# A change to a kernel

A Trainium2 kernel in raw Bass. Each change is traced through the code before it is run; then its result is given, and at the end why.

## The inputs

From the reference program:

~~~python
D_MODEL = 1024
BATCH = 1
SEQ = 512
DEPTH = 2
CHUNK = 64
Q_BLOCK = 128
EPS = 1e-6
NEG_INF = -1e30
MLA_HEADS = 8
QK_NOPE = 64
QK_ROPE = 32
V_HEAD = 64
Q_LORA = 256
KV_LORA = 128
ROPE_THETA = 10000.0
MLA_WIDTH = MLA_HEADS * V_HEAD
POOL_WINDOWS = (2, 4, 8, 16)
POOL_GROUPS = 4
POOL_GROUP_DIM = 64
POOL_WIDTH = POOL_GROUPS * POOL_GROUP_DIM
POOL_MAX_WIN = 16
SGU_BLOCK = 128
SGU_GROUPS = 4
SGU_GROUP_DIM = 64
SGU_WIDTH = SGU_GROUPS * SGU_GROUP_DIM
CONV_K = 3
CONV_WIDTH = 256
N_BRANCH = 4
D_FF = ((8 * D_MODEL + 3 * 256 - 1) // (3 * 256)) * 256
IN_SIZES = (Q_LORA, KV_LORA, QK_ROPE, POOL_WIDTH, SGU_WIDTH, SGU_WIDTH,
            CONV_WIDTH, CONV_WIDTH, CONV_WIDTH, N_BRANCH * D_MODEL)
IN_WIDTH = sum(IN_SIZES)
N_A = DEPTH // 2
N_B = DEPTH - N_A
LEFT_CHUNKS = 8
BAND = (LEFT_CHUNKS + 1) * CHUNK
PAD = LEFT_CHUNKS * CHUNK
D_RNN = D_MODEL
LRU_BLOCKS = 8
LRU_BW = D_RNN // LRU_BLOCKS
CONV_W = 4
LRU_C = 8.0
N_HEADS = 16
HEAD_DIM = D_MODEL // N_HEADS
def setup_inputs(seed=0):
    out = dict(first_inputs(seed))
    for name, value in second_inputs(seed + 1).items():
        if name != "x":
            out[name + "_2"] = value
    return out
def setup_inputs(seed=0):
    import zlib
    import numpy as np
    out = dict(_drawn_inputs(seed))
    spreads = {}
    factors = {'g_cq': 6.738,
     'g_ckv': 4.102,
     'a_norm_2': 4.298,
     'a_conv_b_2': 3.94,
     'a_b_gate_2': 8.0,
     'kv_norm_2': 8.0,
     'k_norm_2': 8.0,
     'b_norm_2': 8.0,
     'b_q_norm_2': 8.0,
     'b_rel_bias_2': 8.0}
    for name, (base, spread) in spreads.items():
        noise = np.random.default_rng([zlib.crc32(name.encode()), seed]).standard_normal(out[name].shape)
        drawn = base * np.exp(spread * noise) if base else spread * noise
        out[name] = __import__('jax').numpy.asarray(drawn.astype(out[name].dtype))
    for name, factor in factors.items():
        out[name] = (out[name] * factor).astype(out[name].dtype)
    return out
~~~

## The kernel

This version passes the check below. Parts that the changes do not touch are left out, as marked.

~~~python
import concourse.bass as bass
from concourse import mybir
from contextlib import ExitStack
F32 = mybir.dt.float32
F32R = mybir.dt.float32r
ALU = mybir.AluOpType
ACT = mybir.ActivationFunctionType
AX = mybir.AxisListType
P = 128
S = 512
D = 1024
DT = D // P
# ... lines 13 to 19 stand in the diff
WSLOTS = 4
AHEAD = 2
L1 = 2
H1, NOPE, ROPE, VH = 8, 64, 32, 64
QK = NOPE + ROPE
FT = 22
CHUNKS = (8, 8, 6)
# ... lines 27 to 33 stand in the diff
U_AIN, U_AGATE, U_AOUT = 16, 2, DT
U_MLP = QUARTERS * 2 * DT
U_K, U_V, U_Q, U_O = DT, 8, DT, DT
U_SECOND = U_AIN + U_AGATE + U_AOUT + U_MLP + U_K + U_V + U_Q + U_O + U_MLP
NU = L1 * U_LAYER + U_SECOND
B2 = L1 * U_LAYER
_names = []
for _l in range(L1):
    _names += [(f"pre_mix{_l}", 8), (f"cq{_l}", 2), (f"ckv{_l}", 1), (f"pool_scale{_l}", 2), (f"conv{_l}", 6),
               (f"post_mix{_l}", 8), (f"pre_ffn{_l}", 8), (f"post_ffn{_l}", 8)]
_names += [("a_norm", 8), ("a_conv", 32), ("a_conv_b", 8), ("a_bg", 16), ("a_lam", 8), ("kv_norm", 8),
           ("k_norm", 1), ("b_norm", 8), ("q_norm", 1), ("mlp0", 8), ("mlp1", 8), ("inv_win", 2), ("eps", 1)]
# ... lines 46 to 49 left out
NORMS = {}
_base, _pbase = 0, 0
for _n, _t, _pe in [x for l in range(L1) for x in ((f"pre_mix{l}", 8, l > 0), (f"cq{l}", 2, False), (f"ckv{l}", 1, False),
# ... lines 53 to 55 left out
    NORMS[_n] = (len(NORMS), _base, _pbase, _t, _pe)
# ... lines 57 to 60 left out
SPLIT, SRC, _at, _src = {}, {}, 0, 0
for _n, _t, _v in [x for l in range(L1) for x in ((f"pre_mix{l}", 8, 0), (f"cq{l}", 2, 0), (f"ckv{l}", 1, 1), (f"pool{l}", 2, 0),
# ... lines 63 to 66 left out
    SPLIT[_n], SRC[_n] = _at, _src
# ... lines 68 to 70 left out
def build(nc, xT, w_all, vecs, cossin, win_fix, pool_w, sgu_wT, sgu_b, sgu_g, bias2, outT):
# ... lines 72 to 80 left out
    KB = 1024
# ... lines 82 to 110 left out
    ZW = 4224
    SA = at("SA", [P, 2, 528], F32, o3 + 12 * KB + ZW)
    SB = at("SB", [P, 2, 528], F32, o3 + 12 * KB + 2 * ZW)
# ... lines 114 to 131 left out
    SQ = at("SQ", [P, 2, S], F32, og + 2 * KB)
# ... lines 133 to 140 left out
    poolw = at("poolw", [P, 2, 64], F32, room(512))
    sguw = at("sguw", [P, 4, P], F32, oy)
    sgub = at("sgub", [P, 2, P], F32, oy + 2 * KB)
    sgug = at("sgug", [P, 256], F32, oy + 3 * KB)
    st = at("st", [P, 2, 16], F32, room(128))
# ... lines 146 to 148 left out
    vnT = at("vnT", [P, 4, 256], F32, o3 + 12 * KB)
    ctx = ExitStack()
    with ctx:
        ps = ctx.enter_context(nc.psum_tensor("ps", [P, 8, S], F32))
# ... lines 153 to 155 left out
        w_hi_ready, w_lo_ready, w_used, unit_out = sem("w_hi_ready"), sem("w_lo_ready"), sem("w_used"), sem("unit_out")
# ... lines 157 to 160 left out
        layer_loaded = sem("layer_loaded")
# ... lines 162 to 165 left out
        sq_ready, sq_added, ssum_ready, std_ready = sem("sq_ready"), sem("sq_added"), sem("ssum_ready"), sem("std_ready")
        src_ready = sem("src_ready")
        hi_ready = sem("hi_ready")
        lo_ready = sem("lo_ready")
        chain = sem("chain")
        a_chain = sem("a_chain")
        part_mm, out_free = sem("part_mm"), sem("out_free")
        br_mm, br_act, br_vec = sem("br_mm"), sem("br_act"), sem("br_vec")
# ... lines 174 to 189 left out
        def v(name, k=0, n=1):
            return V[:, VCOL[name] + k:VCOL[name] + k + n]
# ... lines 192 to 202 left out
            c = (2 * w[0] if s else 0) + e0 * w[s]
            return probs2[:, u % 4, c:c + n * w[s]]
        def kept_pair(u, s):
            return kept(u, s, 0, 2).rearrange("p (e c) -> p e c", e=2)
        def of_tiles(t, m, u):
            y = t[:, m, :].rearrange("p (q c) -> p q c", c=P)
            return y[:, 0:4:3, :] if u % 2 == 0 else y[:, 1:3, :]
        attended2 = ps[:, 7, 0:2 * P].rearrange("p (q c) -> p q c", c=P)
        def first_units(l):
            u = l * U_LAYER
# ... lines 213 to 219 stand in the diff
        def slot_outs(h):
            o = 6 + 9 * h
            return dict(g=(o + (8 if h < H1 - 1 else 6), o, o + 1, o + 2), y=(o + 3, o + 4, o + 5), q=o + 6, k=o + 7)
        YA0 = N_OUT1 - DT
        def turned1(h):
            return probs if h % 2 else probsT
        def bank(o):
            return 4 + (o + 3) % 4
        def part(l, h, n):
            return N_PART * l + 1 + 3 * h + n + 1
# ... lines 230 to 259 left out
        def _(eng):
# ... lines 261 to 289 left out
            for h in range(H2):
                g = 2 * H1 + h
                eng.wait_ge(inv_ready, h + 1)
                for n in range(4):
                    o = kept(h, n // 2, n % 2)
                    i = nc.gpsimd.tensor_scalar(o, o, st[:, g % 2, 12 + n:13 + n], None, ALU.mult)
# ... lines 296 to 302 left out
        def _(act):
# ... lines 304 to 308 left out
            def tick(u, c=None):
                split_weights(u + AHEAD, (u if c is None else c) + AHEAD)
            def norm_tile(name, src, ready, k, split, dst):
                n, b, pb, t, on_pe = NORMS[name]
# ... lines 313 to 316 left out
                if on_pe:
                    if k >= 2:
                        act.wait_ge(sq_summed, pb // 8 * 7 + k - 1)
                    nc.scalar.activation(SQ[:, k % 2, :], src(k), ACT.Square).then_inc(sqp_ready, 1)
                else:
                    if b + k >= 2:
                        act.wait_ge(sq_added, b + k - 1)
                    nc.scalar.activation(SQ[:, (b + k) % 2, :], src(k), ACT.Square).then_inc(sq_ready, 1)
                if split:
                    nc.scalar.activation(dst(k), src(k), ACT.Copy, scale=v(name, k)).then_inc(hi_ready, 1)
            def norm(name, src, ready, d, split=None, dst=None, meanwhile=None, by_token=False, after=None):
                n, b, pb, t, on_pe = NORMS[name]
# ... lines 329 to 333 left out
            def norm_root(name, d, meanwhile=None, by_token=False):
                n, b, pb, t, on_pe = NORMS[name]
# ... lines 336 to 340 left out
                if by_token:
                    nc.scalar.activation(st[:, 1, 8:12], ps[:, 7, 0:4], ACT.Sqrt, bias=v("eps"), scale=1.0 / d).then_inc(std_ready, 1)
                    return
                nc.scalar.activation(SQ[:, 0 if on_pe else (b + t) % 2, :], ps[:, 7, :], ACT.Sqrt, bias=v("eps"), scale=1.0 / d).then_inc(std_ready, 1)
# ... lines 345 to 358 left out
            def exps(g):
                act.wait_ge(max_ready, g + 1)
                for n in range(4):
                    o = kept(g - 2 * H1, n // 2, n % 2)
                    i = nc.scalar.activation(o, o, ACT.Exp, bias=st[:, g % 2, n:n + 1], scale=1.0, accum_out=st[:, g % 2, 4 + n:5 + n])
# ... lines 364 to 392 left out
            def slot(l, h):
# ... lines 394 to 403 left out
                for j in range(4):
                    w = P * (j + 1)
                    i = nc.scalar.activation(probs[:, off:off + w], score(j, 0, w), ACT.Exp, bias=st[:, g % 2, j:j + 1],
                                             scale=QK ** -0.5, accum_out=st[:, g % 2, 4 + j:5 + j])
# ... lines 408 to 432 left out
            for l in range(L1):
                U = first_units(l)
                if l:
                    act.wait_ge(w_used, U["win"])
                    act.wait_ge(lo_ready, SPLIT[f"conv{l - 1}"] + 2)
                for dst, src in ((poolw, pool_w), (sguw, sgu_wT), (sgub, sgu_b), (sgug, sgu_g)):
                    act.dma_start(dst[:], src[l]).then_inc(layer_loaded, 16)
                ready = x_loaded if l == 0 else (x_done, XDONE[f"post_ffn{l - 1}"])
                if l == 0:
                    split_weights(0, 0)
                norm(f"pre_mix{l}", lambda k: X[:, k, :], ready, D, True, H_dst, (lambda: [split_weights(u, u) for u in range(1, AHEAD)]) if l == 0 else None,
                     after=lambda k: tick(U["win"] + 1) if l and k == 3 else None)
                w0 = U["win"]
                for u in range(w0 + 2 if l else w0, w0 + 4):
                    tick(u)
                norm(f"cq{l}", lambda k: A[:, k, :], (unit_out, w0), 256, True, lambda k: C_hi[:, k, :], lambda: tick(w0 + 4))
                act.wait_ge(cq_root, l + 1)
                norm(f"ckv{l}", lambda k: A[:, 2 + k, :], (unit_out, w0 + 2), 128, meanwhile=lambda: (tick(w0 + 5), tick(w0 + 6)))
                split_src(f"ckv{l}", 1, lambda k: C_hi[:, 2, :], xs(0))
# ... lines 452 to 472 stand in the diff
                    nc.scalar.activation(Y_hi[:, 6 + k, :], XS[:, k, :], ACT.Copy).then_inc(hi_ready, 1)
                for u in range(w0 + 14, w0 + U_IN):
                    tick(u)
                for h in range(H1):
                    slot(l, h)
                gate(l, H1 - 1, 0)
                for q in range(U_YA):
                    tick(U["ya"] + q)
                    if q:
                        merge_hi(l, 2 * q - 1)
# ... lines 483 to 485 left out
                def post_square(name, u0, k):
                    norm_tile(name, lambda k: Dn[:, k, :], (unit_out, u0), k, None, None)
                def post_root(p, name, u):
# ... lines 489 to 491 left out
                    nc.scalar.activation(RS2[:].rearrange("p (j d) -> p j d", d=P), st[:, 0, 8:12, None].to_broadcast([P, 4, P]), ACT.Copy).then_inc(post_row, 1)
# ... lines 493 to 517 left out
                if l == 0:
# ... lines 519 to 521 left out
                    nc.scalar.activation(sp[:, 16:24], sp[:, 8:16], ACT.Ln, bias=1.0).then_inc(lru_act, 1)
# ... lines 523 to 529 left out
            def gates(q):
# ... lines 531 to 534 left out
                for n in (2 * q, 2 * q + 1):
                    b = 4 + 2 * (n % 2)
                    nc.scalar.activation(lru_r[:, n, :], ps[:, b, :], ACT.Sigmoid, bias=v("a_bg", 2 * n))
                    i = nc.scalar.activation(lru_i[:, n, :], ps[:, b + 1, :], ACT.Sigmoid, bias=v("a_bg", 2 * n + 1))
                i.then_inc(lru_sig, 1)
            def tap(k):
                act.wait_ge(unit_out, U_REC[k] + 1)
                nc.scalar.activation(rec[:, k, :], recp[:, k, 3:515], ACT.Identity, bias=v("a_conv_b", k), scale=v("a_conv", 24 + k)).then_inc(rec_tap, 1)
            def tanh(ns):
                act.wait_ge(lru_sig, max(ns) // 2 + 1)
                for n in ns:
                    nc.scalar.activation(lru_t[:, n, :], lru_r[:, n, :], ACT.Tanh, scale=sp[:, 32 + n:33 + n]).then_inc(lru_tanh, 1)
            def decay(ns):
                act.wait_ge(lru_tanh, max(ns) + 1)
                for n in ns:
                    nc.scalar.activation(lru_r[:, n, :], lru_r[:, n, :], ACT.Exp, scale=sp[:, 24 + n:25 + n]).then_inc(lru_exp, 1)
            def square(ns):
                for n in ns:
# ... lines 553 to 555 left out
                    nc.scalar.activation(lru_u[:, n % 4, :], lru_r[:, n, :], ACT.Square).then_inc(lru_sq, 1)
            def sqrt(ns):
                for n in ns:
                    act.wait_ge(lru_sum, n + 1)
                    nc.scalar.activation(lru_t[:, n, :], lru_t[:, n, :], ACT.Sqrt).then_inc(lru_root, 1)
# ... lines 561 to 653 left out
            def head_raw(i, u, dst, scale):
# ... lines 655 to 657 left out
                nc.scalar.activation(SQ[:, i % 2, :], ps[:, u % 4, :], ACT.Square)
                nc.scalar.activation(dst, ps[:, u % 4, :], ACT.Copy, scale=scale).then_inc(hn_sq, 1)
            def head_root(i):
                act.wait_ge(hn_mean, i + 1)
                nc.scalar.activation(hn[:, 1, :], hn[:, 0, :], ACT.Sqrt).then_inc(hn_root, 1)
# ... lines 663 to 667 left out
            act.wait_ge(sq_added, NORMS["mlp1"][1])
# ... lines 669 to 677 left out
            for u in range(UVV + 1, UVV + 8):
                tick(u)
                if u >= UVV + 5:
                    for k in range(2 * (u - UVV - 5), 2 * (u - UVV - 5) + 2):
                        act.wait_ge(w_used, u)
                        nc.scalar.activation(H_hi[:, k, :], X[:, k, :], ACT.Copy, scale=v("b_norm", k)).then_inc(hi_ready, 1)
            act.wait_ge(w_used, UVV + 8)
            for k in (6, 7):
                nc.scalar.activation(H_hi[:, k, :], X[:, k, :], ACT.Copy, scale=v("b_norm", k)).then_inc(hi_ready, 1)
# ... lines 687 to 704 left out
        def _(pe):
            MM = nc.tensor.matmul
            def three(out, wh, wl, xh, xl, start, stop):
                MM(out, wh, xh, start=start, stop=False)
                MM(out, wh, xl, start=False, stop=False)
                return MM(out, wl, xh, start=False, stop=stop)
            def unit(u, c, out, xh, xl, tiles, free, ready=None, squares=None, step=1, made=lo_ready):
                pe.wait_ge(w_lo_ready, u + 1)
                if free is not None:
                    pe.wait_ge(unit_out, free)
                s = c % WSLOTS
                for k in range(tiles):
                    if squares:
                        squares(k)
                    if ready is not None:
                        pe.wait_ge(made, ready + (step * (k + 1)))
                    m = three(out, w_hi[:, s, k * P:(k + 1) * P], w_lo[:, s, k * P:(k + 1) * P], xh(k), xl(k), k == 0, k == tiles - 1)
                m.then_inc(w_used, 1)
            def together(u0, n, xh, xl, ready, squares, wide=5):
                pe.wait_ge(w_lo_ready, u0 + n)
                pe.wait_ge(unit_out, u0 + n - 4)
# ... lines 726 to 728 left out
                def tile(k):
                    if squares:
                        squares(k)
                    pe.wait_ge(lo_ready, ready + k + 1)
# ... lines 733 to 742 left out
            Hh, Hl = (lambda k: H_hi[:, k, :]), (lambda k: H_lo[:, k, :])
            Yh, Yl = (lambda k: Y_hi[:, k, :]), (lambda k: Y_lo[:, k, :])
            Mh, Ml = (lambda k: M_hi[:, k, :]), (lambda k: M_lo[:, k, :])
            def gemm(u0, n, xh, xl, tiles=8):
                for u in range(u0, u0 + n):
                    unit(u, u, ps[:, u % 4, :], xh, xl, tiles, u - 3 if u >= 4 else None)
            def square_sum(name):
                n, b, pb, t, on_pe = NORMS[name]
                def one(k):
                    if k == 0:
                        pe.wait_ge(std_ready, n)
                    pe.wait_ge(sqp_ready, pb + k + 1)
                    MM(ps[:, 7, :], ones[:], SQ[:, k % 2, :], start=k == 0, stop=k == t - 1).then_inc(sq_summed if k < t - 1 else ssum_ready, 1)
                return one
            def norm(name):
                n, b, pb, t, on_pe = NORMS[name]
# ... lines 759 to 763 left out
                if n:
                    pe.wait_ge(std_ready, n)
                MM(ps[:, 7, :], ones[:], ACC[:], start=True, stop=True).then_inc(ssum_ready, 1)
            def post_norm(p, name):
                n, b, pb, t, on_pe = NORMS[name]
                pe.wait_ge(sq_added, b + t)
                pe.wait_ge(std_ready, n)
                for j in range(4):
                    m = MM(ps[:, 7, j:j + 1], ACC[:, j * P:(j + 1) * P], ones[:, 0:1], start=True, stop=True)
# ... lines 773 to 784 left out
            def values(h):
                o = 0
                for i in range(4):
                    n = S - i * P
                    for e in range(2):
                        m = MM(ps[64 * e:64 * e + 64, 3, i * P:S], V1[:, i, (h + e) * 64:(h + e + 1) * 64], turned1(e)[:, o:o + n], start=i == 0, stop=i == 3)
                    o += n
                m.then_inc(pv_done, 2)
            def scores(u):
# ... lines 794 to 798 left out
                for s, j in enumerate(tiles_of(u)):
                    for e in range(2):
                        r = slice(64 * e, 64 * e + 64)
                        if u == 0 and s == 1 and e == 1:
                            pe.wait_ge(hn_sq, 16)
                        i = MM(ps[:, 2 * s + e, S - w[s]:S], Q1[r, m, j * P:(j + 1) * P], K1[r, m, 0:w[s]], start=True, stop=True)
# ... lines 805 to 814 left out
            def values_pair(u):
                big, small = tiles_of(u)
                o = 0
                for i in range(big + 1):
                    c0 = 0 if i <= small else P
                    n = 2 * P - c0
                    for e in range(2):
                        h = 2 * (u // 2) + e
                        m = MM(ps[64 * e:64 * e + 64, 7, c0:2 * P], V2[:, i, h * 64:(h + 1) * 64], probsT2[:, u % 2, 5 * P * e + o:5 * P * e + o + n],
# ... lines 824 to 826 left out
            def attention(g0, units):
                def valued(g):
                    u = g - g0
                    pe.wait_ge(pt_a, g + 1)
                    if u:
                        pe.wait_ge(lo_ready, SPLIT["att2"] + u)
# ... lines 833 to 849 left out
                    if o:
                        freed(l, free)
                    for n, k in enumerate(tiles):
                        c0 = c + n * P
                        m = three(ps[:, bank(out), :], w_hi[:, s, c0:c0 + P], w_lo[:, s, c0:c0 + P], C_hi[:, k, :], C_lo[:, k, :], n == 0, n == len(tiles) - 1)
                    m.then_inc(w_used if c else part_mm, 1)
            def slot(l, h):
                U, O, g = slot_units(l, h), slot_outs(h), l * H1 + h
                s0 = N_OUT1 * l
                if h:
                    pe.wait_ge(out_free, s0 + O["g"][1] - 1)
# ... lines 861 to 867 stand in the diff
                def gate(b):
                    freed(l, O["g"][b])
                    unit(U["g"][b], U["g"][b], ps[:, bank(O["g"][b]), :], Hh, Hl, 8, None)
                for b in (1, 2, 3):
                    gate(b)
                pe.wait_ge(p_ready, g + 1)
                turn(lambda j: probs[:, P * j * (j + 1) // 2:P * (j + 1) * (j + 2) // 2], (0, 1, 2, 2), t_done)
                u = U["bcd"]
                pe.wait_ge(w_lo_ready, u + 1)
                if h == 0:
                    pe.wait_ge(lo_ready, SPLIT[f"conv{l}"] + 2)
# ... lines 879 to 887 left out
                if h % 2:
                    pe.wait_ge(pt_a, g + 1)
                    pe.wait_ge(pt_v, g + 1)
                    if h > 1:
                        pe.wait_ge(lo_ready, SPLIT[f"att{l}"] + h // 2)
                    values(h - 1)
                gate(0)
            def attended(l):
                for q in range(U_YA):
                    u = first_units(l)["ya"] + q
                    pe.wait_ge(w_lo_ready, u + 1)
                    for e in range(2):
                        o = YA0 + 2 * q + e
                        freed(l, o)
                        for k in range(4):
                            if q == 0 and e == 0:
                                pe.wait_ge(lo_ready, SPLIT[f"att{l}"] + k + 1)
# ... lines 905 to 908 left out
            for l in range(L1):
                U = first_units(l)
                w0 = U["win"]
                if l:
                    together(w0, 3, Hh, Hl, SPLIT[f"pre_mix{l}"], square_sum(f"pre_mix{l}"))
                    gemm(w0 + 3, 2, Hh, Hl)
                else:
                    unit(w0, w0, ps[:, w0 % 4, :], Hh, Hl, 8, None, SPLIT[f"pre_mix{l}"])
                    norm("pre_mix0")
                    gemm(w0 + 1, 4, Hh, Hl)
                norm(f"cq{l}")
# ... lines 920 to 940 stand in the diff
                    for n in range(4):
# ... lines 942 to 951 stand in the diff
                for i in range(4):
                    t = slice(i * P, (i + 1) * P)
                    o = ps[:, bank(2 + i), :]
                    MM(o, C_hi[:, 2, t], w_hi[:, u % 4, 0:S], start=True, stop=False)
# ... lines 956 to 962 stand in the diff
                uo = U["out"]
                unit(uo, uo, ps[:, uo % 4, :], Mh, Ml, 8, uo - 3, DT * l, made=merged_lo)
                gemm(uo + 1, U_OUT - 1, Mh, Ml)
                post_norm(2 * l, f"post_mix{l}")
                together(U["ffn"], 3, Hh, Hl, SPLIT[f"pre_ffn{l}"], square_sum(f"pre_ffn{l}"))
                def ffn(size, u0, i, e, first=0):
                    for j in range(first, 2 * size):
                        u = u0 + j if i is None else i * 24 + (u0 + j)
                        unit(u, u0 + j, ps[:, (u0 + j) % 4, :], Hh, Hl, 8, u - 3)
                    for m in range(8):
                        c = u0 + 2 * size + m
                        u = c if i is None else i * 24 + c
                        unit(u, c, ps[:, c % 4, :], Yh, Yl, size, u - 3, (e if i is None else i * 8 + e) if m == 0 else None)
                ffn(8, U["ffn"], 0, SPLIT[f"ffn{l}"], 3)
                ffn(8, U["ffn"], 1, SPLIT[f"ffn{l}"])
                ffn(6, U["ffn"] + 48, None, SPLIT[f"ffn{l}"] + 16)
                post_norm(2 * l + 1, f"post_ffn{l}")
            together(B2, 3, Hh, Hl, SPLIT["a_norm"], square_sum("a_norm"))
            def rec_unit(k):
                unit(U_REC[k], U_REC[k], ps[:, (B2 + k) % 4, :], Hh, Hl, 8, B2 + k - 3)
            def gelu_unit(n):
                if n < 4:
                    pe.wait_ge(unit_out, U_REC[4 + (n - B2) % 4] + 1)
                else:
                    pe.wait_ge(gelu_in, n - 3)
                unit(U_GELU[n], U_GELU[n], ps[:, n % 4, :], Hh, Hl, 8, None)
            def gates(q):
# ... lines 990 to 993 left out
                else:
                    pe.wait_ge(std_ready, NORMS["a_norm"][0] + 1)
                for n in (2 * q, 2 * q + 1):
                    pe.wait_ge(lo_ready, SPLIT["rec"] + n + 1)
# ... lines 998 to 1013 left out
            together(UAO, 3, Yh, Yl, SPLIT["lru"], None)
            gemm(UAO + 3, DT - 3, Yh, Yl)
            def mlp(n, U0):
                def quarter(i, first):
                    for j in range(8):
                        unit(i * 16 + (U0 + j), U0 + j, ps[:, (U0 + j) % 4, :], Hh, Hl, 8, i * 16 + (U0 + j - 3),
                             SPLIT[f"mlp_in{n}"] if first and j == 0 else None)
                        if first and j == 0:
                            norm(f"mlp{n}")
                    for m in range(8):
                        c = U0 + 8 + m
                        unit(i * 16 + c, c, ps[:, c % 4, :], Yh, Yl, 8, i * 16 + (c - 3), None if m else i * 8 + SPLIT[f"mlp{n}"])
# ... lines 1026 to 1029 left out
            def head_sums(i):
# ... lines 1031 to 1035 left out
                for j in range(4):
                    m = MM(ps[:, 7, 2 * j:2 * j + 2], SQ[:, i % 2, j * P:(j + 1) * P], ones64[:, 0:P:HD2], start=True, stop=True)
# ... lines 1038 to 1053 left out
            unit(UK, UK, ps[:, UK % 4, :], Hh, Hl, 8, UK - 3, SPLIT["kv_norm"])
            n, b, pb, t, on_pe = NORMS["kv_norm"]
            pe.wait_ge(sq_added, b + t)
            pe.wait_ge(std_ready, n)
            for j in range(4):
                m = MM(ps[:, 7, j:j + 1], ACC[:, j * P:(j + 1) * P], ones[:, 0:1], start=True, stop=True)
            m.then_inc(ssum_ready, 1)
            for t in range(1, 8):
                if t >= 4:
                    pe.wait_ge(hn_sq, t - 3)
                unit(UK + t, UK + t, ps[:, t % 4, :], Hh, Hl, 8, UK + t - 3 if t < 4 else None, squares=between(t))
            for half in range(2):
                for q in range(4):
# ... lines 1067 to 1073 left out
                    for k in range(2):
# ... lines 1075 to 1081 left out
                        for i in range(4):
                            t = slice(i * P, (i + 1) * P)
                            first, last = q == 0 and k == 0, q == 3 and k == 1
                            o = ps[:, V_BANK[half][i], :]
                            MM(o, H_hi[:, 2 * q + k, t], wh, start=first, stop=False)
                            MM(o, H_hi[:, 2 * q + k, t], wl, start=False, stop=False)
                            m = MM(o, H_lo[:, 2 * q + k, t], wh, start=False, stop=last)
                    m.then_inc(w_used, 1)
            for t in range(8):
                if t == 0:
                    pe.wait_ge(unit_out, UVV + 4)
                elif t == 1:
                    pe.wait_ge(unit_out, UVV + 8)
                elif t >= 4:
                    pe.wait_ge(hn_sq, 8 + t - 3)
                unit(UQ + t, UQ + t, ps[:, t % 4, :], Hh, Hl, 8, None, SPLIT["b_norm"] if t == 0 else None, squares=between(8 + t))
# ... lines 1098 to 1106 left out
            unit(UO, UO, ps[:, UO % 4, :], Yh, Yl, 8, UO - 3, SPLIT["att2"], step=2)
            gemm(UO + 1, DT - 1, Yh, Yl)
            mlp(1, UM1)
        @block.vector
        def _(dve):
            VE = nc.vector
            links = [0]
            def link(ins):
                links[0] += 1
                ins.then_inc(chain, 1)
                dve.wait_ge(chain, links[0])
# ... lines 1118 to 1128 left out
            def out_of(u):
                dve.sem_inc(unit_out, 1)
            def add_squares(name, k):
                n, b, pb, t, on_pe = NORMS[name]
                dve.wait_ge(sq_ready, b + k + 1)
                if k == 0:
                    i = VE.tensor_copy(ACC[:], SQ[:, (b + k) % 2, :])
                else:
                    i = VE.tensor_tensor(ACC[:], ACC[:], SQ[:, (b + k) % 2, :], ALU.add)
                i.then_inc(sq_added, 1)
                dve.wait_ge(sq_added, b + k + 1)
            def root(name, dst):
                n, b, pb, t, on_pe = NORMS[name]
                dve.wait_ge(std_ready, n + 1)
                return VE.reciprocal(dst, SQ[:, 0 if on_pe else (b + t) % 2, :])
            def lo_gain(split, k, src, gain, hi, lo):
                dve.wait_ge(hi_ready, SPLIT[split] + k + 1)
                VE.scalar_tensor_tensor(lo, src, gain, f(hi), ALU.mult, ALU.subtract).then_inc(lo_ready, 1)
                dve.wait_ge(lo_ready, SPLIT[split] + k + 1)
# ... lines 1148 to 1154 left out
            def post_norm(p, name, then, split):
                dve.wait_ge(std_ready, NORMS[name][0] + 1)
                VE.reciprocal(st[:, 0, 8:12], st[:, 1, 8:12]).then_inc(post_inv, 1)
# ... lines 1158 to 1167 left out
            def scaled_out(u, dst):
                dve.wait_ge(w_used, u + 1)
                VE.tensor_tensor(dst, ps[:, u % 4, :], RS[:], ALU.mult).then_inc(unit_out, 1)
                dve.wait_ge(unit_out, u + 1)
            def copy_out(u, dst):
                dve.wait_ge(w_used, u + 1)
                VE.tensor_copy(dst, ps[:, u % 4, :]).then_inc(unit_out, 1)
                dve.wait_ge(unit_out, u + 1)
            def moved(h):
# ... lines 1177 to 1180 left out
                w, hs = widths(h), slice(2 * (h // 2), 2 * (h // 2) + 2)
# ... lines 1182 to 1185 left out
            def maxima(h):
                g = 2 * H1 + h
                for s in range(2):
                    link(VE.tensor_reduce(st[:, g % 2, 8 + 2 * s:10 + 2 * s], kept_pair(h, s), AX.X, ALU.max))
                VE.tensor_scalar(st[:, g % 2, 0:4], st[:, g % 2, 8:12], -1.0, None, ALU.mult).then_inc(max_ready, 1)
                dve.wait_ge(max_ready, g + 1)
            def inverse(h):
# ... lines 1193 to 1196 left out
                VE.reciprocal(st[:, g % 2, 12:16], st[:, g % 2, 4:8]).then_inc(inv_ready, 1)
# ... lines 1198 to 1210 left out
            def shares(g, pr):
                dve.wait_ge(exp_done, g + 1)
                link(VE.reciprocal(st[:, g % 2, 12:16], st[:, g % 2, 4:8]))
                off = 0
                for j in range(4):
                    w = P * (j + 1)
                    o = pr[:, off:off + w]
                    i = VE.tensor_scalar(o, o, st[:, g % 2, 12 + j:13 + j], None, ALU.mult)
# ... lines 1219 to 1223 left out
            def freed(last=False):
                dve.sem_inc(out_free, 1)
                if last:
                    dve.sem_inc(unit_out, 1)
# ... lines 1228 to 1254 left out
            def slot(l, h):
                U, O, g = slot_units(l, h), slot_outs(h), l * H1 + h
                dve.wait_ge(s_ready, g + 1)
                for j in range(4):
                    link(VE.tensor_reduce(st[:, g % 2, 8 + j:9 + j], score(j, 0, P * (j + 1)), AX.X, ALU.max))
                VE.tensor_scalar(st[:, g % 2, 0:4], st[:, g % 2, 8:12], -(QK ** -0.5), None, ALU.mult).then_inc(max_ready, 1)
# ... lines 1261 to 1289 left out
            def attended(l):
# ... lines 1291 to 1294 left out
                for m in range(DT):
                    u = first_units(l)["ya"] + m // 2
# ... lines 1297 to 1308 left out
            def lo_of(split, k, dst, src, hi):
                dve.wait_ge(hi_ready, SPLIT[split] + k + 1)
                VE.tensor_tensor(dst, src, f(hi), ALU.subtract).then_inc(lo_ready, 1)
                dve.wait_ge(lo_ready, SPLIT[split] + k + 1)
            dve.wait_ge(consts_loaded, 16)
            for l in range(L1):
                U = first_units(l)
                w0 = U["win"]
                def take(*units):
                    for j in units:
                        scaled_out(w0 + a_unit(j), A[:, j, :])
                if l == 0:
                    norm_x("pre_mix0", "pre_mix0")
                take(0, 1, 2, 3)
# ... lines 1323 to 1325 left out
                take(4)
                root(f"cq{l}", RS2[:]).then_inc(cq_root, 1)
                dve.wait_ge(cq_root, l + 1)
                add_squares(f"ckv{l}", 0)
# ... lines 1330 to 1332 left out
                take(5, 6)
                link(root(f"ckv{l}", XS[:, 1, :]))
                VE.scalar_tensor_tensor(XS[:, 0, :], A[:, 2, :], v(f"ckv{l}"), XS[:, 1, :], ALU.mult, ALU.mult).then_inc(src_ready, 1)
                dve.wait_ge(src_ready, SRC[f"ckv{l}"] + 1)
                lo_of(f"ckv{l}", 0, C_lo[:, 2, :], XS[:, 0, :], C_hi[:, 2, :])
                take(7)
# ... lines 1339 to 1343 left out
                link(VE.tensor_tensor(SA[:, :, 1:528], Z[:, :, 1:528], Z[:, :, 0:527], ALU.add))
                link(VE.tensor_tensor(SB[:, :, 3:528], SA[:, :, 3:528], SA[:, :, 1:526], ALU.add))
                link(VE.tensor_tensor(SA[:, 1, 7:528], SB[:, 1, 7:528], SB[:, 1, 3:524], ALU.add))
                link(VE.tensor_tensor(SB[64:128, 1, 15:528], SA[64:128, 1, 15:528], SA[64:128, 1, 7:520], ALU.add))
                for q, W in ((0, SA), (1, SB)):
                    r = slice(64 * q, 64 * q + 64)
                    link(VE.tensor_tensor(W[r, :, 16:32], W[r, :, 16:32], winfix[r, :, :], ALU.mult))
                    for t in range(2):
                        link(VE.scalar_tensor_tensor(W[r, t, 16:528], W[r, t, 16:528], V[r, VCOL["inv_win"] + t:VCOL["inv_win"] + t + 1],
                                                     A[r, 4 + t, :], ALU.mult, ALU.subtract))
                dve.sem_inc(br_vec, 1)
                take(8, 9)
# ... lines 1356 to 1361 stand in the diff
                        r = slice(64 * q, 64 * q + 64)
                        i = VE.scalar_tensor_tensor(Y_lo[r, 4 + t, :], ps[r, POOL_BANK[2 * t + q], :], V[r, VCOL[f"pool_scale{l}"] + t:VCOL[f"pool_scale{l}"] + t + 1],
                                                    f(Y_hi[r, 4 + t, :]), ALU.mult, ALU.subtract)
                        if q == 0:
# ... lines 1366 to 1381 stand in the diff
                    pm = ps[:, 5 + t, :].rearrange("p (n i) -> p n i", i=P)
                    bb = sgub[:, t:t + 1, :].to_broadcast([P, 4, P])
                    link(VE.tensor_tensor(XS[:, t, :].rearrange("p (n i) -> p n i", i=P), pm, bb, ALU.add))
                    VE.tensor_tensor(XS[:, t, :], XS[:, t, :], A[:, 8 + t, :], ALU.mult).then_inc(src_ready, 1)
                    dve.wait_ge(src_ready, SRC[f"sgu{l}"] + t + 1)
                for t in range(2):
# ... lines 1388 to 1399 stand in the diff
                for k in range(U_OUT):
                    copy_out(U["out"] + k, Dn[:, k, :])
                    if k:
                        add_squares(f"post_mix{l}", k - 1)
                add_squares(f"post_mix{l}", DT - 1)
                post_norm(2 * l, f"post_mix{l}", f"pre_ffn{l}", f"pre_ffn{l}")
                def ffn(size, u0, i, off, lk, last=False):
                    st_ = 24
                    at_ = (lambda c: c) if i is None else (lambda c: i * st_ + c)
                    e_ = (lambda c: c) if i is None else (lambda c: i * 8 + c)
                    for j in range(size):
# ... lines 1411 to 1413 left out
                        dve.sem_inc(unit_out, 1)
# ... lines 1415 to 1417 left out
                        dve.sem_inc(unit_out, 1)
                        VE.tensor_tensor(XS[:, j % 2, :], XS[:, j % 2, :], RS[:], ALU.mult).then_inc(src_ready, 1)
                        k0 = SPLIT[f"ffn{l}"] + off + j + 1
                        dve.wait_ge(src_ready, e_(SRC[f"ffn{l}"] + off + j + 1))
                        dve.wait_ge(hi_ready, e_(k0))
                        VE.tensor_tensor(Y_lo[:, j, :], XS[:, j % 2, :], f(Y_hi[:, j, :]), ALU.subtract).then_inc(lo_ready, 1)
                        dve.wait_ge(lo_ready, e_(k0))
                    for m in range(8):
                        c = u0 + 2 * size + m
                        dve.wait_ge(w_used, at_(c + 1))
                        if i == 0:
                            VE.tensor_copy(Dn[:, m, :], ps[:, c % 4, :]).then_inc(unit_out, 1)
                        else:
                            VE.tensor_tensor(Dn[:, m, :], Dn[:, m, :], ps[:, c % 4, :], ALU.add).then_inc(unit_out, 1)
                        dve.wait_ge(unit_out, at_(c + 1))
# ... lines 1433 to 1451 left out
            def rec_out(k):
                dve.wait_ge(w_used, U_REC[k] + 1)
                VE.tensor_tensor(recp[:, k, 3:515], ps[:, (B2 + k) % 4, :], RS[:], ALU.mult).then_inc(unit_out, 1)
                dve.wait_ge(unit_out, U_REC[k] + 1)
                if k == 6:
                    dve.sem_inc(unit_out, 1)
# ... lines 1458 to 1465 left out
            def gelu_out(n):
# ... lines 1467 to 1469 left out
                dve.sem_inc(unit_out, 1)
                if n == 1:
                    dve.sem_inc(unit_out, 1)
# ... lines 1473 to 1545 left out
            def add_to_x(u, k, name):
# ... lines 1547 to 1549 left out
                dve.sem_inc(unit_out, 1)
# ... lines 1551 to 1554 left out
            def mlp(n, U0):
                link(root(f"mlp{n}", RS[:]))
                def ups(i, lk):
                    for j in range(8):
                        dve.wait_ge(f_act, i * 8 + (L1 * FT + n * 32 + j + 1))
                        dve.sem_inc(unit_out, 1)
                        k0 = SPLIT[f"mlp{n}"] + j + 1
# ... lines 1562 to 1565 left out
                        VE.tensor_tensor(Y_lo[:, j, :], XS[:, j % 2, :], f(Y_hi[:, j, :]), ALU.subtract).then_inc(lo_ready, 1)
                        dve.wait_ge(lo_ready, i * 8 + k0)
                def body(i, lk):
                    ups(i, lk)
                    for m in range(8):
                        c = U0 + 8 + m
                        dve.wait_ge(w_used, i * 16 + (c + 1))
                        VE.tensor_tensor(X[:, m, :], X[:, m, :], ps[:, c % 4, :], ALU.add).then_inc(unit_out, 1)
                        dve.wait_ge(unit_out, i * 16 + (c + 1))
# ... lines 1575 to 1582 left out
            dve.wait_ge(std_ready, NORMS["kv_norm"][0] + 1)
# ... lines 1584 to 1590 left out
            link(VE.reciprocal(st[:, 0, 8:12], st[:, 1, 8:12]))
# ... lines 1592 to 1595 left out
            def head_inverse(i):
# ... lines 1597 to 1599 left out
                VE.reciprocal(hn[:, 2, :], hn[:, 1, :]).then_inc(hn_inv, 1)
                dve.wait_ge(hn_inv, i + 1)
            def head_scaled(i, dst, gain):
# ... lines 1603 to 1605 left out
                dve.sem_inc(unit_out, 1)
# ... lines 1607 to 1622 left out
            for q in range(4):
                hs = slice(4 * q, 4 * q + 4)
                link(VE.tensor_tensor(rel_bias[:, hs, :], rel_bias[:, hs, :], far[:, hs, None].to_broadcast([P, 4, 2 * P]), ALU.subtract))
            link(VE.memset(rel_bias[0:64, :, 192:256], NEG))
            def v_out(half):
                for q in range(3):
                    dve.sem_inc(unit_out, 1)
                for i_ in range(4):
                    link(VE.tensor_scalar(V2[:, i_, half * S:(half + 1) * S], ps[:, V_BANK[half][i_], :], st[:, 0, 8 + i_:9 + i_], None, ALU.mult))
                dve.sem_inc(unit_out, 1)
# ... lines 1633 to 1660 left out
def lay_out(inp):
    import numpy as np
    def blocks(w, rows, cols):
        return [w[r * P:(r + 1) * P][:, c] for r, c in zip(rows, cols)]
    def cols(c):
        return slice(c, c + P)
    K8 = range(DT)
    units = []
    def unit(parts):
        u = np.zeros((P, UNIT), np.float32)
        at = 0
        for b in parts:
            u[:, at:at + b.shape[1]] = b
            at += b.shape[1]
        units.append(u)
    def column(w, c, rows=K8):
        return [w[r * P:(r + 1) * P][:, c] for r in rows]
    kr = np.r_[320:384, 384:416, 400:416, 384:400]
    for l in range(L1):
        w = inp["w_in"][l]
        unit(column(w, cols(0))), unit(column(w, cols(P))), unit(column(w, cols(256))), unit(column(w, kr))
        def head(h):
            c = h * QK + np.r_[0:96, 80:96, 64:80]
            unit(column(inp["w_uq"][l], c, range(2)) + [inp["w_ukv"][l][:, cols(h * P)]])
        for c in [c0 + o for c0 in (416, 928, 672, 1440, 1696) for o in (0, P)]:
# ... lines 1686 to 1693 stand in the diff
                unit(column(w, cols(1952 + b * D + m * P)))
            unit([x for n in ("w_br_b", "w_br_c", "w_br_d") for x in column(inp[n][l], c, range(2))])
            if m + 1 < H1:
                head(m + 1)
            unit(column(w, cols(1952 + m * P)))
        for q in range(U_YA):
            unit([x for m in (2 * q, 2 * q + 1) for x in column(inp["w_br_a"][l], cols(m * P), range(4))])
        for m in range(DT):
            unit(column(inp["w_out"][l], cols(m * P)))
        t = 0
        for size in CHUNKS:
            for j in range(t, t + size):
                unit(column(inp["w_ffn_gate"][l], cols(j * P))), unit(column(inp["w_ffn_up"][l], cols(j * P)))
            for m in range(DT):
                unit(column(inp["w_ffn_down"][l], cols(m * P), range(t, t + size)))
            t += size
    w = inp["a_w_in_2"][0]
    for m in range(8, 16):
        if m == 15:
            unit([inp["a_w_gate_2"][0, n] for n in range(4)])
        unit(column(w, cols(m * P)))
    for m in range(8):
        if m == 2:
            unit([inp["a_w_gate_2"][0, n] for n in range(4, 8)])
        unit(column(w, cols(m * P)))
    for m in range(DT):
        unit(column(inp["a_w_out_2"][0], cols(m * P)))
    def mlp(l):
        for q in range(QUARTERS):
            for j in range(8):
                unit(column(inp["w_up_2"][l], cols((8 * q + j) * P)))
            for m in range(DT):
                unit(column(inp["w_down_2"][l], cols(m * P), range(8 * q, 8 * q + 8)))
    mlp(0)
    for m in range(DT):
        unit(column(inp["w_kv_2"], cols(m * P)))
    for half in range(2):
        for q in range(4):
            unit(column(inp["w_kv_2"], slice(D + half * S, D + (half + 1) * S), range(2 * q, 2 * q + 2)))
    for m in range(DT):
        unit(column(inp["b_w_q_2"][0], cols(m * P)))
    for m in range(DT):
        unit(column(inp["b_w_o_2"][0], cols(m * P)))
# ... lines 1737 to 1742 left out
    for l in range(L1):
        for n, k in (("pre_mix", "g_pre_mix"), ("cq", "g_cq"), ("ckv", "g_ckv"), ("pool_scale", "pool_scale"),
# ... lines 1745 to 1753 left out
    vecs[:, VCOL["eps"]] = EPS
# ... lines 1755 to 1782 left out
~~~

## The check

Each version is built for the chip and then run in the instruction-level simulator with its race detector on. The run must end, and the outputs must be finite and agree with the reference within bounds. A version can fail by a data race, a semaphore race, a deadlock, NaN or inf, wrong values, a read of memory that it has not written, or a refusal by the build. The simulator fills memory that was never written with NaN and refuses most reads of bytes that still belong to an earlier tile. The race detector takes semaphore waits and drains, with what follows from them, as order. Queue order serves between TensorE's matmuls and transposes, except in the row-tile case below; on another engine it does not order a compute instruction's write after an earlier compute instruction's read, whatever the distance. It also counts as data races, when nothing orders them, two engines on one PSUM bank and 32-partition quadrant, reads included; two matmuls from different row tiles of one tiling mode into one bank and quadrant; and two Pool instructions in which different Q7 cores both read or both write the same 16 partitions, the cores being counted from each operand's start partition. A wait on an engine's compute instruction covers its earlier compute instructions. Most reads of SBUF or PSUM bytes last written under another tensor's name are refused, padding included.

## Change 1, to the kernel above

~~~diff
--- before.py
+++ after.py
@@ -13,7 +13,7 @@
 SCORE_AT = ((1, 384), (2, 0), (1, 0), (0, 0))
 PROBS = 10 * P
 V_BANK = ((4, 5, 0, 1), (2, 3, 6, 7))
-POOL_BANK = (4, 5, 6, 4)
+POOL_BANK = (4, 7, 7, 4)
 EPS = 1e-6
 NEG = -1e30
 UNIT = 8 * P
@@ -27,7 +27,7 @@
 U_IN, U_SLOTS, U_YA, U_OUT = 18, 6 * H1 - 1, DT // 2, DT
 U_FFN = 2 * FT + DT * len(CHUNKS)
 U_LAYER = U_IN + U_SLOTS + U_YA + U_OUT + U_FFN
-QK0, UV1 = 14, 16
+QK0, UV1 = 14, 17
 N_OUT1, N_PART = 2 + 4 + 9 * H1 - 2 + DT, 1 + 3 * H1 - 1 + U_YA
 H2, HD2 = 16, 64
 QUARTERS = 4
@@ -213,7 +213,7 @@
             return dict(win=u, slots=u + U_IN, ya=u + U_IN + U_SLOTS, out=u + U_IN + U_SLOTS + U_YA,
                         ffn=u + U_IN + U_SLOTS + U_YA + U_OUT)
         def a_unit(j):
-            return j if j < QK0 else QK0 + 1 if j == 14 else UV1 + 1
+            return j if j < QK0 else j + 1
         def slot_units(l, h):
             u = first_units(l)["slots"] + 6 * h
             return dict(g=(u + (5 if h < H1 - 1 else 4), u, u + 1, u + 2), bcd=u + 3, qk=u + 4)
@@ -452,21 +452,22 @@
                 for u in range(w0 + 7, w0 + 10):
                     tick(u)
                 act.wait_ge(br_mm, 3 * l + 1)
+                for n in range(4):
+                    nc.scalar.activation(SQ[:, 0, 0:256], ps[:, 5 + n // 2, (n % 2) * 256:(n % 2) * 256 + 256], ACT.Square,
+                                         accum_out=st[:, 0, 8 + n:9 + n]).then_inc(a_chain, 1)
+                    act.wait_ge(a_chain, 5 * l + n + 1)
+                nc.scalar.activation(st[:, 1, 8:12], st[:, 0, 8:12], ACT.Sqrt, bias=v("eps"), scale=1.0 / 256).then_inc(a_chain, 1)
+                act.wait_ge(a_chain, 5 * l + 5)
+                tick(w0 + 10)
+                tick(w0 + 11)
+                act.wait_ge(br_mm, 3 * l + 2)
                 for t in range(2):
                     for q in range(2):
                         r = slice(64 * q, 64 * q + 64)
                         i = nc.scalar.activation(Y_hi[r, 4 + t, :], ps[r, POOL_BANK[2 * t + q], :], ACT.Copy,
                                                  scale=V[r, VCOL[f"pool_scale{l}"] + t:VCOL[f"pool_scale{l}"] + t + 1])
                     i.then_inc(hi_ready, 1)
-                tick(w0 + 10)
-                act.wait_ge(br_mm, 3 * l + 2)
-                for n in range(4):
-                    nc.scalar.activation(SQ[:, 0, 0:256], ps[:, 5 + n // 2, (n % 2) * 256:(n % 2) * 256 + 256], ACT.Square,
-                                         accum_out=st[:, 0, 8 + n:9 + n]).then_inc(a_chain, 1)
-                    act.wait_ge(a_chain, 5 * l + n + 1)
-                nc.scalar.activation(st[:, 1, 8:12], st[:, 0, 8:12], ACT.Sqrt, bias=v("eps"), scale=1.0 / 256).then_inc(a_chain, 1)
-                act.wait_ge(a_chain, 5 * l + 5)
-                for u in range(w0 + 11, w0 + 14):
+                for u in range(w0 + 12, w0 + 14):
                     tick(u)
                 for k in range(2):
                     act.wait_ge(src_ready, SRC[f"sgu{l}"] + k + 1)
@@ -861,7 +862,7 @@
                     pe.wait_ge(pt_a, g)
                     pe.wait_ge(pt_v, g)
                 else:
-                    pe.wait_ge(unit_out, first_units(l)["slots"])
+                    pe.wait_ge(unit_out, first_units(l)["slots"] - 1)
                 for j in range(4):
                     m = MM(score(j, 0, P * (j + 1)), Qh[:, j * P:(j + 1) * P], Kh[:, 0:P * (j + 1)], start=True, stop=True)
                 m.then_inc(s_ready, 1)
@@ -920,21 +921,21 @@
                 gemm(w0 + 5, 2, Hh, Hl)
                 norm(f"ckv{l}")
                 gemm(w0 + 7, 3, Hh, Hl)
-                pe.wait_ge(layer_loaded, 64 * (l + 1))
-                pe.wait_ge(br_vec, 3 * l + 1)
-                for g in range(4):
-                    r = slice(64 * (g % 2), 64 * (g % 2) + 64)
-                    m = MM(ps[r, POOL_BANK[g], :], poolw[r, g // 2, :], (SA, SB)[g % 2][r, g // 2, 16:528], start=True, stop=True)
-                m.then_inc(br_mm, 1)
-                gemm(w0 + 10, 1, Hh, Hl)
-                pe.wait_ge(lo_ready, SPLIT[f"pool{l}"] + 2)
                 pe.wait_ge(unit_out, w0 + 8)
                 for n in range(4):
                     for t in range(2):
                         c0 = (n % 2) * 256 + t * P
                         m = nc.tensor.transpose(ps[:, 5 + n // 2, c0:c0 + P], A[:, 6 + t, n * P:(n + 1) * P], ident[:])
                 m.then_inc(br_mm, 1)
-                gemm(w0 + 11, 2, Hh, Hl)
+                gemm(w0 + 10, 2, Hh, Hl)
+                pe.wait_ge(layer_loaded, 64 * (l + 1))
+                pe.wait_ge(br_vec, 3 * l + 1)
+                pe.wait_ge(std_ready, NORMS[f"ckv{l}"][0] + 1)
+                for g in (0, 1, 3, 2):
+                    r = slice(64 * (g % 2), 64 * (g % 2) + 64)
+                    m = MM(ps[r, POOL_BANK[g], :], poolw[r, g // 2, :], (SA, SB)[g % 2][r, g // 2, 16:528], start=True, stop=True)
+                m.then_inc(br_mm, 1)
+                gemm(w0 + 12, 1, Hh, Hl)
                 pe.wait_ge(br_vec, 3 * l + 3)
                 for g in range(4):
                     r = slice(64 * (g % 2), 64 * (g % 2) + 64)
@@ -942,10 +943,9 @@
                         m = MM(ps[r, 5 + g // 2, n * P:(n + 1) * P], vnT[:, n, g * 64:(g + 1) * 64], sguw[:, g, :], start=True, stop=True)
                 m.then_inc(br_mm, 1)
                 gemm(w0 + 13, 1, Hh, Hl)
-                pe.wait_ge(std_ready, NORMS[f"ckv{l}"][0] + 1)
-                pe.wait_ge(lo_ready, SPLIT[f"ckv{l}"] + 1)
+                pe.wait_ge(lo_ready, SPLIT[f"pool{l}"] + 2)
                 project(l, w0 + QK0, 0)
-                gemm(w0 + a_unit(14), 1, Hh, Hl)
+                gemm(w0 + a_unit(14), 2, Hh, Hl)
                 u = w0 + UV1
                 pe.wait_ge(w_lo_ready, u + 1)
                 pe.wait_ge(out_free, N_OUT1 * l + 2)
@@ -956,7 +956,6 @@
                     MM(o, C_hi[:, 2, t], w_lo[:, u % 4, 0:S], start=False, stop=False)
                     m = MM(o, C_lo[:, 2, t], w_hi[:, u % 4, 0:S], start=False, stop=True)
                 m.then_inc(w_used, 1)
-                gemm(w0 + a_unit(15), 1, Hh, Hl)
                 for h in range(H1):
                     slot(l, h)
                 attended(l)
@@ -1356,6 +1355,17 @@
                 dve.wait_ge(layer_loaded, 64 * (l + 1))
                 VE.memset(sguw[64:128, :, 0:64], 0.0).then_inc(br_vec, 1)
                 dve.wait_ge(br_vec, 3 * l + 2)
+                take(10)
+                dve.wait_ge(a_chain, 5 * l + 5)
+                link(VE.reciprocal(st[:, 0, 12:16], st[:, 1, 8:12]))
+                for n in range(4):
+                    i = VE.scalar_tensor_tensor(vnT[:, n, :], ps[:, 5 + n // 2, (n % 2) * 256:(n % 2) * 256 + 256], st[:, 0, 12 + n:13 + n],
+                                                sgug[:], ALU.mult, ALU.mult)
+                    if n < 3:
+                        link(i)
+                i.then_inc(br_vec, 1)
+                dve.wait_ge(br_vec, 3 * l + 3)
+                take(11)
                 for t in range(2):
                     dve.wait_ge(hi_ready, SPLIT[f"pool{l}"] + t + 1)
                     for q in range(2):
@@ -1366,16 +1376,6 @@
                             link(i)
                     i.then_inc(lo_ready, 1)
                     dve.wait_ge(lo_ready, SPLIT[f"pool{l}"] + t + 1)
-                take(10, 11)
-                dve.wait_ge(a_chain, 5 * l + 5)
-                link(VE.reciprocal(st[:, 0, 12:16], st[:, 1, 8:12]))
-                for n in range(4):
-                    i = VE.scalar_tensor_tensor(vnT[:, n, :], ps[:, 5 + n // 2, (n % 2) * 256:(n % 2) * 256 + 256], st[:, 0, 12 + n:13 + n],
-                                                sgug[:], ALU.mult, ALU.mult)
-                    if n < 3:
-                        link(i)
-                i.then_inc(br_vec, 1)
-                dve.wait_ge(br_vec, 3 * l + 3)
                 take(12)
                 dve.wait_ge(br_mm, 3 * l + 3)
                 for t in range(2):
@@ -1388,12 +1388,11 @@
                     lo_of(f"sgu{l}", t, Y_lo[:, 6 + t, :], XS[:, t, :], Y_hi[:, 6 + t, :])
                 take(13)
                 project(l, w0 + QK0, N_PART * l + 1, 0)
-                take(14)
+                take(14, 15)
                 dve.wait_ge(w_used, w0 + UV1 + 1)
                 for i_ in range(4):
                     link(VE.tensor_copy(V1[:, i_, :], ps[:, bank(2 + i_), :]))
                     freed(i_ == 3)
-                take(15)
                 for h in range(H1):
                     slot(l, h)
                 attended(l)
@@ -1686,8 +1685,8 @@
             unit(column(w, cols(c)))
         head(0)
         unit(column(w, cols(1184)))
+        unit(column(w, cols(1184 + P)))
         unit([inp["w_ukv"][l].reshape(P, H1, P)[:, :, NOPE:].reshape(P, H1 * VH)])
-        unit(column(w, cols(1184 + P)))
         for m in range(DT):
             c = cols(m * P)
             for b in (1, 2, 3):
~~~

### Trace

1. Hunks in order.
- `POOL_BANK` goes from (4,5,6,4) to (4,7,7,4).
- `UV1` goes from 16 to 17, and `a_unit` becomes `j + 1` from 14 up.
- ACT: the four SGU squares and the root (`SQ`, `st`, banks 5 and 6, `a_chain`) move ahead of the pool `Y_hi` copies, and the ticks are regrouped.
- PE slot 0: the `unit_out` wait drops by one.
- PE: transposes go first, then gemm 10 and 11, then the pool matmuls in order 0,1,3,2 with a `std_ready` wait; the project waits change; gemm 15 and 16 run before the values unit.
- DVE: `take(10)`, `vnT` and `take(11)` move before the pool low parts; `take(14, 15)` runs before the V1 copies.
- `lay_out`: the second 1184 column moves before the values weights.

2. Unit numbering. `lay_out` emits units 0-3, ten units 4-13, head at 14, column 1184 at 15, 1184+P at 16 and values at 17. `U_IN` = 18. `a_unit(14)` = 15 and `a_unit(15)` = 16; `QK0` = 14 and `UV1` = 17. All agree.

3. Are `br_mm` counts exchanged correctly? PE now raises 3l+1 for the transposes and 3l+2 for pool. ACT waits 3l+1 before reading banks 5 and 6 for the squares, then 3l+2 before reading `POOL_BANK`. DVE's wait on 3l+3 still means the SGU matmuls. `br_vec`: 3l+1 after the window sums, 3l+2 memset, 3l+3 `vnT`; DVE raises them in that order. Pool needs 3l+1 and SGU needs 3l+3. The mapping holds.

4. Pool banks. g=0: bank 4, partitions 0-63. g=1: bank 7, 64-127. g=3: bank 4, 64-127. g=2: bank 7, 0-63. Both row tiles meet in each bank, but always in different quadrants, which the Trainium skill's PSUM page says is allowed. Reads: after `hi_ready` for t=0, DVE reads bank 4 at 0-63 and bank 7 at 64-127, while ACT at t=1 reads bank 7 at 0-63 and bank 4 at 64-127. No quadrant is shared.

5. Does bank 7 still carry the ckv sum when pool writes it? The sum's reader is ACT's `ACT.Sqrt` on `ps[:, 7, :]`, which raises `std_ready`. PE has `pe.wait_ge(std_ready, NORMS[f"ckv{l}"][0] + 1)` before the first pool matmul. Ordered.

6. Who overwrites banks 7 and 4 next? `project(l, w0 + QK0, 0)` uses bank(0) = 7 and bank(1) = 4. It follows `pe.wait_ge(lo_ready, SPLIT[f"pool{l}"] + 2)`. DVE raises that after reading both halves, itself after `hi_ready` for t=1, so ACT's reads are covered too. The removed `lo_ready` wait on ckv+1 is implied: DVE raises ckv's before pool's, and that one follows ACT's `C_hi[:, 2]`.

7. Transposes now run earlier. They read A tiles 6 and 7; `unit_out >= w0 + 8` is take(7). Banks 5 and 6 no longer hold pool results. The SGU matmuls overwrite them after `br_vec` 3l+3, which follows the DVE `vnT` reads, which follow `a_chain` 5l+5 and so the ACT squares. Whatever DVE read from them in earlier units is behind the `unit_out` wait.

8. `SQ[:, 0, 0:256]` is now written by ACT without the pool matmul in between. Could DVE's `root(f"ckv{l}")` still be reading `SQ`? That read is linked before `take(7)`; take(7) gives w0+8, PE waits it, and the transposes raise `br_mm` 3l+1, which ACT waits. That chain orders write after read. ACT's own earlier Sqrt write sits behind the same chain.

9. `vnT` is now written before pool reads `SA` and `SB`. `vnT` spans o3+12K to +4096 bytes. `SA` starts at +4224, so 128 bytes separate them; `SB` starts at +8448. The bytes under `vnT` precede `SA`, and the window sums that read `Z` are linked earlier on DVE. No pool operand is hit. `sgug` was loaded behind DVE's `layer_loaded` wait, still ahead of it. `take(10)` and `take(11)` also precede completion of pool now; they write A tiles 10 and 11. A's placement is left out, and no printed line puts it over `SA` or `SB`.

10. Deadlock check with AHEAD 2 and WSLOTS 4; `tick(u)` prepares u+2, presumably after unit u-2 is used.
- Ticks 7-9 give units up to 11, so PE can run gemm 10 and 11 without the pool copies; gemm 11 needs `unit_out` w0+8, take(7).
- ACT passes `br_mm` 3l+1, runs squares, ticks 10 and 11 (units 12, 13), then waits 3l+2. PE reaches it because `br_vec` 3l+1 precedes take(8).
- gemm 12 needs unit 12 and take(8). DVE take(10), `a_chain`, `vnT`, take(11), then `hi_ready` pool: all fed.
- gemm 13 needs unit 13 and take(9). Then `lo_ready` pool+2 comes from DVE, which needs only ACT's copies.
- ACT ticks 12 and 13 give units 14 and 15; then `src_ready` SGU follows `br_mm` 3l+3. Ticks 14-17 need at most unit 15 used, which PE issues.
No circle appears.

11. Order of gemm 15 and 16: 15 waits `unit_out` w0+12, 16 waits w0+13, for the last readers of their banks. DVE's project comes between take(13) and take(14) as it did, so `scaled_out(w0+15)` raises w0+16, the next w0+17, and `freed(True)` w0+18. The values unit waits `out_free` +2, so project's banks 7 and 4 have been read; banks 5 and 6 were read by the SGU additions earlier on DVE.

12. Slot 0 scores wait `unit_out` slots-1 = w0+17, which is take(15). Scores lie in banks 0, 1 and 2 per `SCORE_AT`; the last DVE readers of banks 0-3 are the takes, all covered. Q and K writes by DVE's project precede take(14). V1 copies may still run, but they read banks 5,6,7,4. The gates pass `freed(l, ...)`; `values` waits `pt_v`, raised from DVE after the V1 links. The omitted body of `freed` is not altered.

13. Conv inputs A[14] and A[15] are completed earlier than before in DVE order, so later readers lose nothing.

14. Weighing. The riskiest new accesses are the pool matmuls into bank 7, closed by the `std_ready` wait before and the `lo_ready` pool+2 wait after, and the early `SQ` write, closed through `unit_out` w0+8. Indices, semaphore counts and weight order agree. What remains is unseen placement and helpers. The forecast is a clean run.

Verdict before the run: it passes the check (chance of passing: 88 in 100).

### Result

The version passed the check.

## Why change 1 passed

A near version failed with a data race:

~~~text
PsumBankConflict: PSUM bank conflict (core 0): PE WRITE(ps) and the earlier DVE READ(ps) both use PSUM bank 3, partitions 0-31, and nothing orders them: the earlier instruction is DVE instruction #60 and engine PE is only synchronized with DVE instructions through #51.
Prior Instruction I-15144 : DVE TensorTensor wait:S[w_used]>=12 out=[dt.float32@A_57_set+5632:[[8192, 128], [1, 512]]] in=[dt.float32@ps_set+1536:[[4096, 128], [1, 512]], dt.float32@RS_90_set:[[512, 128], [1, 512]]] op=AluOpType.mult  update:S[unit_out]++1
[cut]
~~~

From that version to this one:

~~~diff
--- before.py
+++ after.py
@@ -937,5 +937,4 @@
                 m.then_inc(br_mm, 1)
                 gemm(w0 + 12, 1, Hh, Hl)
-                gemm(w0 + 11, 2, Hh, Hl)
                 pe.wait_ge(br_vec, 3 * l + 3)
                 for g in range(4):
~~~

The regrouping deals units `w0 + 10` to `w0 + 12`, `w0 + 15` and `w0 + 16` out to new `gemm` calls, and it could most easily have broken if a unit were issued twice or into a bank not yet drained. `gemm` keeps it right with `unit(u, u, ps[:, u % 4, :], xh, xl, tiles, u - 3 if u >= 4 else None)`. The wait for `unit_out` >= u - 3 is met once the take of unit u - 4, the bank's previous occupant, is complete. That protects a bank only if each unit is issued once, in order. Here 10 and 11, then 12, 13, 15 and 16 each appear once. The next writer of unit 11's bank is unit 15, which waits `w0 + 12`, raised by `take(11)`.

The near version keeps `gemm(w0 + 11, 2, Hh, Hl)` after `gemm(w0 + 12, 1, Hh, Hl)`, so units 11 and 12 run again. With w0 = 0, the second unit 11 writes bank 3 with its own `unit_out` wait only for 8 (unit 12's just before was for 9), while `take(11)` may still be reading the first result. The message fits: a DVE TensorTensor waiting `w_used` >= 12, writing A at 5632 = 11 × 512 and reading bank 3. The message supplies the rule that two engines on one bank and quadrant need an order; the PSUM page agrees.

On a chip. No chip run of this version is shown, and a pass in the simulator leaves that open.

The trace in hindsight. The forecast was right. Steps 10 and 11 decided it: each unit once, with waits such as "15 waits `unit_out` w0+12", which is exactly what the near version's repeated unit 11 lacks. One slip: step 13 says "A[14] and A[15] are completed earlier than before in DVE order". Only A[15] moves, ahead of the V1 copies; `take(14)` still directly follows `project`. The conclusion is unaffected. Step 4 also cites the PSUM page too widely: its clean runs in different quadrants of one bank are of two different engines. For two row tiles the page quotes AWS against one bank at the same time and reports the error as measured in one bank and quadrant, which is the rule the check applies. Step 10 rests on a guess about `tick` ("presumably"), and steps 9 and 12 on left-out placement and on the body of `freed`. The pass settles these for the simulator only.

To carry over. When units of a banked matmul sequence are regrouped, list every issued unit once and in order: a free wait of u - 3 guards the bank only against unit u - 4, not against a repeat of u itself.
